# A change to a kernel

A Trainium2 kernel in Tile. Each change is traced through the code before it is run; then its result is given, and at the end why.

## The inputs

From the reference program:

~~~python
D_MODEL = 1024
BATCH = 1
SEQ = 1024
DEPTH = 1
CHUNK = 64
N_META = 16
EPS = 1e-6
POOL_GROUPS = 4
POOL_WINDOWS = (2, 4, 8, 16)
POOL_WIDTH = D_MODEL // 4
POOL_GDIM = POOL_WIDTH // POOL_GROUPS
CONV_WIDTH = D_MODEL // 4
CONV_KSIZE = 31
FOX_HEADS = 8
FOX_HEAD_DIM = 64
FOX_WIDTH = FOX_HEADS * FOX_HEAD_DIM
Q_BLOCK = 128
N_BRANCH = 3
IN_SPLITS = (POOL_WIDTH, CONV_WIDTH, CONV_WIDTH, FOX_WIDTH, FOX_WIDTH, FOX_WIDTH, FOX_HEADS, N_BRANCH * D_MODEL)
N_IN = sum(IN_SPLITS)
N_GROUPS = 4
EXPERTS_PER_GROUP = 4
N_EXPERTS = N_GROUPS * EXPERTS_PER_GROUP
TOP_K = 2
EXPERT_HIDDEN = D_MODEL // 4
MAX_STREAM_OFFSET = 4096
D_RNN = D_MODEL
LRU_BLOCK_W = 256
LRU_BLOCKS = D_RNN // LRU_BLOCK_W
CONV_W = 4
LRU_C = 8.0
MLA_HEADS = 16
V_HEAD = D_MODEL // MLA_HEADS
QK_NOPE = 64
QK_ROPE = 32
QK_HEAD = QK_NOPE + QK_ROPE
Q_LORA = 768
KV_LORA = 256
ROPE_THETA = 10000.0
N_BRANCH_2 = 2
IN_SPLITS_2 = (D_RNN, D_RNN, Q_LORA, KV_LORA, QK_ROPE, N_BRANCH_2 * D_MODEL)
def setup_inputs(seed=0):
    out = dict(first_inputs(seed))
    for name, value in second_inputs(seed + 1).items():
        if name != "x":
            out[name + "_2"] = value
    return out
def setup_inputs(seed=0):
    import zlib
    import numpy as np
    out = dict(_drawn_inputs(seed))
    spreads = {}
    factors = {'router_g_b': 3.791,
     'router_e_b': 6.258,
     'lru_ba_2': 54.642,
     'lru_bx_2': 33.655,
     'q_a_g_2': 4.033,
     'kv_a_g_2': 3.708,
     'q_norm_g_2': 4.871,
     'k_norm_g_2': 4.809,
     'router_group_b_2': 17.303,
     'router_expert_b_2': 13.926}
    for name, (base, spread) in spreads.items():
        noise = np.random.default_rng([zlib.crc32(name.encode()), seed]).standard_normal(out[name].shape)
        drawn = base * np.exp(spread * noise) if base else spread * noise
        out[name] = __import__('jax').numpy.asarray(drawn.astype(out[name].dtype))
    for name, factor in factors.items():
        out[name] = (out[name] * factor).astype(out[name].dtype)
    return out
~~~

## The kernel

This version passes the check below. Parts that the changes do not touch are left out, as marked.

~~~python
from contextlib import ExitStack
import numpy as np
import concourse.bass as bass
import concourse.tile as tile
from concourse import mybir
from concourse._compat import with_exitstack
F32 = mybir.dt.float32
F32R = mybir.dt.float32r
BF = mybir.dt.bfloat16
I32 = mybir.dt.int32
AF = mybir.ActivationFunctionType
OP = mybir.AluOpType
AX = mybir.AxisListType
PSUM = bass.MemoryType.PSUM
DRAM = bass.MemoryType.DRAM
T = 1024
D = 1024
NM = 16
NT = 8
# ... lines 20 to 25 stand in the diff
        nc = self.nc = tc.nc
        self.te, self.ve, self.ac, self.gp, self.sy = nc.tensor, nc.vector, nc.scalar, nc.gpsimd, nc.sync
        ent = ctx.enter_context
        self.cst = ent(tc.tile_pool(name="cst", bufs=1))
        self.slab = ent(tc.tile_pool(name="slab", bufs=1))
        self.psp = ent(tc.tile_pool(name="psp", bufs=8, space=PSUM))
        self.dr = ent(tc.tile_pool(name="dr", bufs=1, space=DRAM))
        ent(tc.manual_schedule())
        self.wq, self.wi, self.wdma, self.wspl = [], 0, 0, 0
        self.wstage, self.wready = {}, {}
        self.LD, self.LS = 3, 1
        self.nsm = 0
# ... lines 38 to 44 stand in the diff
        self.nsm += 1
        return self.cst.tile(shape, dt, name=name or f"c{self.nsm}")
    def s(self, n, dt=F32, tag="sm", bufs=12):
        return self.slab.tile([128, n], dt, name=f"{tag}{n}", tag=f"{tag}{n}", bufs=bufs)
    def d(self, shape, dt, name):
        return self.dr.tile(shape, dt, name=name)
# ... lines 51 to 53 left out
    def w_add(self, loads, n, eng=None, split=True):
        self.wq.append((loads, n, eng, split))
    def w_emit(self, i):
        loads, n, eng, split = self.wq[i]
        st = self.t()
        for dst, src in loads:
# ... lines 60 to 65 left out
        loads, n, eng, split = self.wq[i]
# ... lines 67 to 81 left out
    def w(self):
        self.w_ahead()
        r = self.wready.pop(self.wi)
        self.wi += 1
        return r
# ... lines 87 to 89 left out
    def mm(self, out, lhsT, rhs, start, stop):
        self.te.matmul(out, lhsT, rhs, start=start, stop=stop)
    def consts(self):
        ve, gp, A = self.ve, self.gp, self.A
        jp = self.h(I32)
        gp.iota(jp[:, :128], pattern=[[1, 128]], base=0, channel_multiplier=-1)
        self.idn = self.c([128, 128])
# ... lines 97 to 103 left out
        self.mT1 = self.c([128, 256], BF)
        ve.memset(self.mT1[:, :128], NEG)
        ve.tensor_scalar(self.mT1[:, 128:], jp[:, :128], 0.0, NEG, op0=OP.is_lt, op1=OP.mult)
        self.mQ1 = self.c([128, 128], BF)
        ve.tensor_scalar(self.mQ1, jp[:, :128], 0.0, NEG, op0=OP.is_gt, op1=OP.mult)
        self.mT2 = self.c([128, 256], BF)
# ... lines 110 to 112 left out
        self.mQ2 = self.c([128, 128], BF)
# ... lines 114 to 116 left out
        gp.iota(self.io, pattern=[[1, 128]], base=0, channel_multiplier=0, allow_small_or_imprecise_dtypes=True)
        self.pcol = self.c([128, 1])
        gp.iota(self.pcol, pattern=[[1, 1]], base=0, channel_multiplier=1, allow_small_or_imprecise_dtypes=True)
        self.tid = self.c([128, 16])
        gp.iota(self.tid, pattern=[[1, 8], [0, 2]], base=0, channel_multiplier=0,
                allow_small_or_imprecise_dtypes=True)
        self.one16 = self.c([128, 16, 2])
        ve.memset(self.one16, 0.0)
        self.zero16 = self.c([128, 16, 2])
# ... lines 126 to 128 left out
        for half in range(2):
# ... lines 130 to 137 left out
        self.ones1 = self.c([128, 2])
# ... lines 139 to 143 left out
    def bcast(self, ap, n, tl=None):
        r = self.c([128, n]) if tl is None else tl
        self.gp.dma_start(r[:, :n], bass.AP(tensor=ap.tensor, offset=ap.offset, ap=[[0, 128], [1, n]]))
        return r
    def rstd(self, ss, n, width, rows=128):
        ve = self.ve
# ... lines 150 to 163 left out
    def to_T(self, xs, half, g, uh, ul):
        for k in range(8):
            ps = self.p()
            for i in range(4):
                self.te.transpose(ps[:, i * 128:(i + 1) * 128], xs[i][:, k * 128:(k + 1) * 128], self.idn)
            sl = slice(half * 512, half * 512 + 512)
# ... lines 170 to 176 stand in the diff
        for k in range(nk):
            ks = slice(k * 128, k * 128 + 128)
            for w, us in ((wh, ((uh, 0), (ul, 1))), (wl, ((uh, 0),))):
                for u, j in us:
                    f = k == 0 and w is wh and j == 0
                    e = k == nk - 1 and w is wl
                    self.mm(pa, w[:, ks], u[k][:, 0:512], f, e)
# ... lines 184 to 200 stand in the diff
                n = max(c1 - s0, 256)
                ps = self.p()
                last = j == len(ch) - 1
                self.mm(ps[:, :n], qA[:KM, i * 128:(i + 1) * 128], kA[:KM, s0:s0 + n], True, not last)
# ... lines 205 to 244 stand in the diff
                    c -= 128
                s = self.p()
                ksl = slice(kc, kc + rows)
                qsl = slice(q0 + c, q0 + 512)
                self.mm(s[:rows, c:], kA[:KF, ksl], qA[:KF, qsl], True, False)
                self.mm(s[:rows, c:], kA[:K0, ksl], qB[:K0, qsl], False, False)
                self.mm(s[:rows, c:], kB[:K0, ksl], qA[:K0, qsl], False, not diag)
                if diag:
                    w = 128 + ext
                    self.mm(s[:, c:c + w], self.idb, H["mT"][:, 128 - ext:256], False, True)
                pf, ph, pl = self.h(), self.h(F32R), self.h(F32R)
# ... lines 256 to 277 stand in the diff
            sl = slice(half * 512, half * 512 + 512)
            self.ve.tensor_mul(out[:, sl], y[:, sl], ps)
    def plan_one(self):
# ... lines 281 to 292 stand in the diff
            colt(c0)
        wc = A["w_out_c"][0].rearrange("(k p) c -> p k c", p=128)
        wa = A["w_out_a"][0].rearrange("(k p) c -> p k c", p=128)
        wb = A["w_out_b"][0].rearrange("(k p) c -> p k c", p=128)
        for m in range(8):
            ms = slice(m * 128, m * 128 + 128)
            colt(2312 + 2048 + 128 * m)
            self.w_add([(lambda t: t[:, 0:512].rearrange("p (k c) -> p k c", k=4), wc[:, :, ms])], 512)
        for m in range(8):
            ms = slice(m * 128, m * 128 + 128)
# ... lines 303 to 308 left out
    def u_one(self):
        A = self.A
        self.uh = [self.t(F32R) for _ in range(8)]
        self.ul = [self.t(F32R) for _ in range(8)]
        x = A["x"][0]
        g = self.col(A["norm1_g"][0], 8)
        for half in range(2):
# ... lines 316 to 333 left out
        ps = self.p()
        for k in range(8):
            self.te.transpose(ps[:, k * NM:(k + 1) * NM], mt[:NM, k * 128:(k + 1) * 128], self.idn[:NM, :NM])
        f = self.h()
        self.ve.tensor_tensor(f[:, :128].rearrange("p (k t) -> p k t", k=8),
                              ps[:, :128].rearrange("p (k t) -> p k t", k=8),
# ... lines 340 to 384 stand in the diff
        fb = self.h()
        w, u, l, z, lf = (fb[:, i * n:(i + 1) * n] for i in range(5))
        ve.tensor_scalar(w, x, -1.0, None, op0=OP.mult)
        ve.tensor_tensor(w, w, x, op=OP.min)
        ac.activation(w, w, AF.Exp)
        self.log1p(w, u, l, z)
        ve.tensor_scalar(z, x, 0.0, None, op0=OP.min)
        ve.tensor_sub(lf, z, l)
        fr = self.t()
        lfv = lf.rearrange("p (b h) -> p b h", b=9)
        for b in range(9):
            rows = NM if b == 0 else 128
# ... lines 397 to 409 left out
    def log1p(self, w, u, l, z):
        ve = self.ve
        ve.tensor_scalar(u, w, 1.0, None, op0=OP.add)
        self.ac.activation(l, u, AF.Ln)
        ve.tensor_scalar(u, u, -1.0, None, op0=OP.add)
        ve.tensor_scalar(z, u, 0.0, None, op0=OP.is_equal)
        ve.tensor_add(u, u, z)
        ve.reciprocal(u, u)
        ve.tensor_mul(l, l, u)
# ... lines 419 to 455 stand in the diff
        self.ve.memset(z, 0.0)
        for E, S in self.ES:
            ys = self.ys[E] = self.d([(E + 15) * 128, D], F32, f"ys{E}")
            for b in range(E + S, E + 15):
# ... lines 460 to 491 stand in the diff
        for c in range(2):
# ... lines 493 to 514 left out
        for half in range(2):
# ... lines 516 to 546 left out
        A, ac, ve = self.A, self.ac, self.ve
        pb = self.col(A["pool_b"][0].rearrange("g c -> (g c)"), 2)
        psc = self.col(A["pool_scale"][0], 2)
        self.ya = []
# ... lines 551 to 586 left out
        ac, ve = self.ac, self.ve
        ych = []
        for pr in range(4):
# ... lines 590 to 609 left out
        self.ms = self.d([8, 128, T], F32, "ms1")
# ... lines 611 to 625 left out
        self.ya = self.yb = None
    def ytile(self, W, o, ys, nk):
        wh, wl = W
        pa, pb = self.p(), self.p()
# ... lines 630 to 645 left out
    def mix_out(self, mg, resid, g_ffn, wr_g, wr_e, br_g, br_e, E, tag):
        ac, ve, te = self.ac, self.ve, self.te
        W = [self.w() for _ in range(8)]
# ... lines 649 to 672 left out
        pend = None
        for i in range(8):
# ... lines 675 to 699 left out
            pend = (i, v)
# ... lines 701 to 703 left out
    def route(self, L, E, S, tag):
        ac, ve, te = self.ac, self.ve, self.te
        EG = E // 4
# ... lines 707 to 715 stand in the diff
                return t.rearrange("p (a b c) -> p a b c", b=shape[2], c=shape[3])
            return t
# ... lines 718 to 741 left out
        ve.tensor_tensor(dg, gl, bc(gm, 4), op=OP.subtract)
# ... lines 743 to 753 left out
        ve.scalar_tensor_tensor(es2, oh1, NEG, es, op0=OP.mult, op1=OP.add)
# ... lines 755 to 762 left out
        ve.tensor_scalar(r, d, 1.0, None, op0=OP.add)
# ... lines 764 to 774 left out
        ve.tensor_tensor(Ab, Ak[0], Ak[1], op=OP.add)
# ... lines 776 to 790 left out
        ve.tensor_tensor_scan(oe, n, nov, 0.0, op0=OP.mult, op1=OP.add)
        ve.tensor_sub(ob, oe, nov)
        rk, ov, ex = (mk([128, 16]) for _ in range(3))
# ... lines 794 to 801 left out
        q, rr, bk, t1 = (mk([128, 16]) for _ in range(4))
# ... lines 803 to 808 left out
        ve.tensor_scalar(bk, q, 1.0, None, op0=OP.is_ge)
        ve.tensor_mul(t1, t1, bk)
        ve.tensor_add(bk, ex, t1)
        sl = mk([128, 16])
        ve.scalar_tensor_tensor(sl, bk, 128.0, rr, op0=OP.mult, op1=OP.add)
        slot = sm.tile([128, 16], I32, name="slot", tag="slot", bufs=1)
        ve.tensor_copy(slot, sl)
        ps = self.p()
# ... lines 817 to 836 left out
        ve.tensor_reduce(ei, cmp, axis=AX.X, op=OP.add)
        ve.tensor_scalar(ei, ei, float(E - 1), None, op0=OP.min)
        wf = sm.tile([128, MS, 6], F32, name="wf", tag="wf", bufs=1)
        for kk in range(4):
# ... lines 841 to 844 left out
        ve.tensor_scalar(p4, self.pcol, 4.0, None, op0=OP.mult)
# ... lines 846 to 851 left out
        return dict(cw=cw, slot=slot, idx=idx, wi=wi, E=E, S=S, nr=nr)
# ... lines 853 to 855 left out
        g1 = w1.rearrange("e (p kk k) h -> (e p kk) (k h)", kk=4, k=2)
# ... lines 857 to 877 left out
        ac, ve, te, gp = self.ac, self.ve, self.te, self.gp
        NB = r["E"] + r["S"]
        ys = self.ys[r["E"]]
        X, Hn, HT = {}, {}, {}
# ... lines 882 to 958 left out
        ac, ve, te, gp = self.ac, self.ve, self.te, self.gp
        E, S = r["E"], r["S"]
        g1 = w1.rearrange("e (p kk k) h -> (e p kk) (k h)", kk=4, k=2)
# ... lines 962 to 1016 left out
        gp, ve = self.gp, self.ve
# ... lines 1018 to 1027 left out
    def plan_two(self):
        A = self.A
        wk = A["w_in_2"][0].rearrange("(k p) c -> p k c", p=128)
# ... lines 1031 to 1058 left out
        A, ve = self.A, self.ve
        fg = self.t()
# ... lines 1061 to 1063 left out
        self.uh = [self.t(F32R) for _ in range(8)]
        self.ul = [self.t(F32R) for _ in range(8)]
        for half in range(2):
# ... lines 1067 to 1083 left out
    def lru(self):
        A, ac, ve = self.A, self.ac, self.ve
# ... lines 1086 to 1091 left out
        ve.tensor_tensor(w, w, lam, op=OP.min)
# ... lines 1093 to 1098 left out
        self.yas = self.d([8, 128, T], F32, "yas")
        self.g1s = self.d([8, 128, T], F32, "g1s")
        for hb in range(4):
# ... lines 1102 to 1163 left out
            for j in range(2):
                c = 2 * hb + j
                pa, pb, _ = self.projT(self.w(), self.uh, self.ul)
                g = self.t()
                ac.activation(g[:, 0:512], pa, AF.Sigmoid)
                ac.activation(g[:, 512:1024], pb, AF.Sigmoid)
                self.gp.dma_start(self.g1s[c], g[:, :T])
    def latents(self):
        A, ac, ve = self.A, self.ac, self.ve
        gq = self.col(A["q_a_g_2"][0], 6)
# ... lines 1174 to 1179 stand in the diff
                pa, pb, _ = self.projT(self.w(), self.uh, self.ul)
                hi, lo = self.t(F32R), self.t(F32R)
                if acc is None:
                    acc = self.t()
                for ps, half in ((pa, 0), (pb, 1)):
                    sl = slice(half * 512, half * 512 + 512)
# ... lines 1186 to 1189 left out
                    else:
                        sq = self.h()
                        ac.activation(sq, ps, AF.Square)
                        ve.tensor_add(acc[:, sl], acc[:, sl], sq)
                lst.append((hi, lo))
            ps = self.p()
            for i in range(8):
                self.te.matmul(ps[:, 2 * i:2 * i + 2], acc[:, i * 128:(i + 1) * 128], self.ones1,
# ... lines 1198 to 1210 stand in the diff
                for j, u in ((0, self.uh), (1, self.ul)):
                    self.te.matmul(ps[:, i * 32:(i + 1) * 32], u[k].bitcast(F32)[:, cs],
# ... lines 1213 to 1223 stand in the diff
        ab = self.t()
        an = iter([ab[:, i * 128:(i + 1) * 128] for i in range(8)])
        ang = next(an)
        a3 = lambda t: t.rearrange("p (t i) -> p t i", i=16)
        ve.tensor_tensor(a3(ang), pos[:, :, None].to_broadcast([128, 8, 16]),
                         fr[:, None, :].to_broadcast([128, 8, 16]), op=OP.mult)
        tp = 2 * np.pi
        c1 = 6.28125
# ... lines 1232 to 1234 left out
        for shift in (0.25, 0.0):
# ... lines 1236 to 1245 left out
            ve.tensor_scalar(r, r, 3.1415925, -3.1415925, op0=OP.min, op1=OP.max)
            o = next(an)
# ... lines 1248 to 1266 stand in the diff
        gkc = self.c([128, 1])
        ve.memset(self.qcol, sc)
        self.gp.dma_start(gkc[:64], A["q_norm_g_2"].rearrange("o p -> p o")[0:64])
        ve.tensor_scalar(self.qcol[:64], gkc[:64], sc, None, op0=OP.mult)
# ... lines 1271 to 1273 left out
    def rope(self, x1, x2, tb, o1, o2, a, n):
        ve = self.ve
        tb_ = self.h()
        v = []
        for j in range(4):
            t = tb_[:, j * a * n:(j + 1) * a * n]
            v.append(t.rearrange("p (a n) -> p a n", a=a) if len(x1.shape) == 3 else
                     t.rearrange("p (a h n) -> p a h n", a=x1.shape[1], h=x1.shape[2]))
        for j, x in enumerate((x1, x2, x1, x2)):
# ... lines 1283 to 1301 stand in the diff
                pq, pk = self.p(), self.p()
                for kk in range(6):
                    wh, wl = WQ[kk // 2]
                    o = (kk % 2) * 384
                    uh, ul = self.qc[kk]
# ... lines 1307 to 1312 stand in the diff
                    for u, w in ((uh, wh), (uh, wl), (ul, wh)):
                        self.mm(pk, u[:, cs], w[:, kk * 512:kk * 512 + 512],
                                kk == 0 and u is uh and w is wh, kk == 1 and u is ul)
                rq, rv = self.rq[:, i:i + 1], self.rkv[:, i:i + 1]
                pkv = pk.rearrange("p (h c) -> p h c", h=4)
                ac.activation(qv[:, ii].rearrange("p h c -> p (h c)"), pq[:, :384], AF.Copy, scale=rq)
                ac.activation(kv[:, ii, :, 0:64], pkv[:, :, 0:64], AF.Copy, scale=rv)
                o = (i % 4) * 264
                vhv = vh[i // 4][:, o:o + 264].rearrange("p (h c) -> p h c", h=4)
                vlv = vl[i // 4][:, o:o + 264].rearrange("p (h c) -> p h c", h=4)
# ... lines 1323 to 1330 stand in the diff
            ac.activation(s2.rearrange("p (i h c) -> p i h c", i=2, h=4), kv[:, :, :, 0:64], AF.Square)
            ve.tensor_reduce(sv[:, 1], s2.rearrange("p (i h c) -> p i h c", i=2, h=4), axis=AX.X, op=OP.add)
            ve.tensor_tensor(sv[:, 1], sv[:, 1],
                             self.kss[:, 2 * ip:2 * ip + 2, None].to_broadcast([128, 2, 4]), op=OP.add)
# ... lines 1335 to 1339 left out
            ve.tensor_tensor(kv[:, :, :, 64:96],
                             self.kr[:, 2 * ip:2 * ip + 2, None, :].to_broadcast([128, 2, 4, 32]),
                             rv4[:, 1, :, :, None].to_broadcast([128, 2, 4, 32]), op=OP.mult)
            tb = [t[:, 2 * ip:2 * ip + 2, None, :].to_broadcast([128, 2, 4, 16]) for t in self.rt]
# ... lines 1344 to 1412 stand in the diff
        b1, b2 = {}, {}
        self.ES = ((16, S1), (32, S2))
        self.plan_one()
        self.plan_moe(A["exp_w1"][0], A["exp_w3"][0], A["exp_w2"][0], 16, S1, b1)
        self.plan_two()
        self.plan_moe(A["w_gate_2"][0], A["w_up_2"][0], A["w_down_2"][0], 32, S2, b2)
# ... lines 1419 to 1425 stand in the diff
        self.conv_one()
        self.pool_one()
        self.merge_one()
        self.uh = self.ul = None
# ... lines 1430 to 1480 left out
~~~

## The check

Each version is built for the chip and then run in the instruction-level simulator with its race detector on. The run must end, and the outputs must be finite and agree with the reference within bounds. A version can fail by a data race, a semaphore race, a deadlock, NaN or inf, wrong values, a read of memory that it has not written, or a refusal by the build. The simulator fills memory that was never written with NaN and refuses most reads of bytes that still belong to an earlier tile. Tile gives a tile its slot at its first write; tiles of one tag take their slots in the order in which the code first writes them, while other ready work may be reordered; a deadlock over slots is found when the kernel is built. The race detector takes semaphore waits and drains, with what follows from them, as order. Queue order serves between TensorE's matmuls and transposes, except in the row-tile case below; on another engine it does not order a compute instruction's write after an earlier compute instruction's read, whatever the distance. It also counts as data races, when nothing orders them, two engines on one PSUM bank and 32-partition quadrant, reads included; two matmuls from different row tiles of one tiling mode into one bank and quadrant; and two Pool instructions in which different Q7 cores both read or both write the same 16 partitions, the cores being counted from each operand's start partition. A wait on an engine's compute instruction covers its earlier compute instructions. Most reads of SBUF or PSUM bytes last written under another tensor's name are refused, padding included.

## Change 1, to the kernel above

~~~diff
--- before.py
+++ after.py
@@ -20,6 +20,25 @@
 SLOT = 1056
 NEG = -1.0e30
 EPS = 1e-6
+class Side:
+    def __init__(self, ratio):
+        self.q, self.done, self.unit, self.credit, self.ratio = [], set(), -1, 0.0, ratio
+    def add(self, tag, gen, after=-1):
+        self.q.append((tag, gen, after))
+    def step(self):
+        tag, gen, _ = self.q[0]
+        try:
+            self.credit -= next(gen)
+        except StopIteration:
+            self.q.pop(0)
+            self.done.add(tag)
+    def pull(self, cost):
+        self.credit = min(self.credit + cost * self.ratio, 3000.0)
+        while self.credit > 0 and self.q and self.q[0][2] <= self.unit:
+            self.step()
+    def ensure(self, tag):
+        while tag not in self.done:
+            self.step()
 class Kern:
     def __init__(self, ctx, tc, A, out, dbg=None):
         self.ctx, self.tc, self.A, self.out, self.dbg_out = ctx, tc, A, out, dbg or {}
@@ -38,7 +57,7 @@
     def t(self, dt=F32):
         return self.slab.tile([128, SLOT], dt, name="s4", tag="s4", bufs=39)
     def h(self, dt=F32):
-        return self.slab.tile([128, 512], dt, name="s2", tag="s2", bufs=9)
+        return self.slab.tile([128, 512], dt, name="s2", tag="s2", bufs=12)
     def p(self):
         return self.psp.tile([128, 512], F32, name="ps", tag="ps", bufs=8)
     def c(self, shape, dt=F32, name=None):
@@ -170,7 +189,7 @@
             self.ac.activation(uh[k][:, sl], ps, AF.Copy, scale=g[:, k:k + 1])
             self.ve.scalar_tensor_tensor(ul[k][:, sl], ps, g[:, k:k + 1], uh[k][:, sl],
                                          op0=OP.mult, op1=OP.subtract)
-    def projT(self, W, uh, ul, um=None, nk=8):
+    def projT_g(self, W, uh, ul, um=None, nk=8):
         wh, wl = W
         pa, pb = self.p(), self.p()
         pm = self.p() if um else None
@@ -184,17 +203,26 @@
                     self.mm(pb, w[:, ks], u[k][:, 512:1024], f, e)
                     if um:
                         self.mm(pm[:, :NM], w[:, ks], um[j][:, k * NM:(k + 1) * NM], f, e)
+            yield 1300
         return pa, pb, pm
-    def attn_max(self, H):
+    def projT(self, *a, **k):
+        g = self.projT_g(*a, **k)
+        while True:
+            try:
+                next(g)
+            except StopIteration as e:
+                return e.value
+    def attn_max(self, H, half):
         qA, kA, KM, off = H["qA"], H["kA"], H["KM"], H["off"]
-        mx = self.slab.tile([128, 8, 3], F32, name="mx", tag="mx", bufs=2)
+        mx = self.slab.tile([128, 4, 3], F32, name="mx", tag="mx", bufs=3)
         b1, b2 = off + 384, off + 896
-        self.ve.memset(mx, NEG)
-        for i in range(8):
+        self.gp.memset(mx, NEG)
+        for ii in range(4):
+            i = 4 * half + ii
             end = off + 128 * (i + 1)
             ch = [(0, min(b1, end), 0)]
             if end > b1:
-                ch.append((b1, min(b2, end), b1))
+                ch.append((b1, min(b2, end), min(b1, end - 256)))
             if end > b2:
                 ch.append((b2, end, end - 256))
             for j, (c0, c1, s0) in enumerate(ch):
@@ -205,40 +233,51 @@
                 if last:
                     o = end - 128 - s0
                     self.mm(ps[:, o:o + 128], self.idb, H["mQ"], False, True)
-                self.ve.tensor_reduce(mx[:, i, j:j + 1], ps[:, c0 - s0:c1 - s0], axis=AX.X, op=OP.max)
-            yield
-        m = self.s(8, tag="mm", bufs=2)
+                self.ve.tensor_reduce(mx[:, ii, j:j + 1], ps[:, c0 - s0:c1 - s0], axis=AX.X, op=OP.max)
+                yield n / 2.4
+        m = self.s(4, tag="mm", bufs=3)
         self.ve.tensor_reduce(m, mx, axis=AX.X, op=OP.max)
+        yield 0
         ps = self.p()
-        self.te.transpose(ps[:8, :128], m, self.idn)
-        m8 = self.slab.tile([8, 128], F32R, name="m8", tag="m8", bufs=2)
-        self.ac.activation(m8, ps[:8, :128], AF.Copy, scale=-1.0)
+        self.te.transpose(ps[:4, :128], m, self.idn)
+        m8 = self.slab.tile([4, 128], F32R, name="m8", tag="m8", bufs=3)
+        self.ac.activation(m8, ps[:4, :128], AF.Copy, scale=-1.0)
         r = H["KF"] - 1
-        self.gp.dma_start(qA[r:r + 1, 0:T].rearrange("o (b q) -> o b q", b=8), m8)
-        yield
-    def attn_main(self, H, side):
-        qA, qB, kA, kB, K0, KF, off = (H[x] for x in ("qA", "qB", "kA", "kB", "K0", "KF", "off"))
-        for half in range(2):
+        self.gp.dma_start(qA[r:r + 1, half * 512:half * 512 + 512].rearrange("o (b q) -> o b q", b=4), m8)
+        yield 130
+    def attn_stream(self, units, side, lag=2):
+        pend, later = [], []
+        def pv(it):
+            H, U, half, j, rows, c, ph, pl, first, last = it
+            if first:
+                U["pv"] = self.p()
+            o = U["pv"]
+            vh, vl = H["v"](j)
+            self.mm(o[:66, c:], vh[:rows], ph[:rows, c:512], first, False)
+            self.mm(o[:66, c:], vh[:rows], pl[:rows, c:512], False, False)
+            if first:
+                U["keep"] = (vl, ph)
+            else:
+                self.mm(o[:66, c:], vl[:rows], ph[:rows, c:512], False, False)
+            if last:
+                vl, ph = U.pop("keep")
+                self.mm(o[:66, :], vl, ph, False, True)
+                f = H["done"](half, U.pop("pv"))
+                if f:
+                    later.append([4, f])
+        for u, (tag, geth, half) in enumerate(units):
+            side.unit = u
+            side.ensure(tag)
+            H = geth()
+            qA, qB, kA, kB, K0, KF, off = (H[x] for x in ("qA", "qB", "kA", "kB", "K0", "KF", "off"))
             q0 = 512 * half
             blocks = [(j, off + 128 * j, 128) for j in range(4 * half + 4)]
             if off:
                 blocks.insert(1, (-1, 0, NM))
-            pv = self.p()
-            pend = []
-            def pvs(item, last):
-                j, rows, c, ph, pl = item
-                vh, vl = H["v"](j)
-                first = j == 0
-                self.mm(pv[:66, c:], vh[:rows], ph[:rows, c:512], first, False)
-                self.mm(pv[:66, c:], vh[:rows], pl[:rows, c:512], False, False)
-                if not first:
-                    self.mm(pv[:66, c:], vl[:rows], ph[:rows, c:512], False, False)
-                else:
-                    H["keep"] = (vl, ph)
-            for j, kc, rows in blocks:
-                qs = max(q0, 128 * j)
+            U = {}
+            for n, (j, kc, rows) in enumerate(blocks):
                 diag = j >= 4 * half
-                c = qs - q0
+                c = max(q0, 128 * j) - q0
                 ext = 0
                 if 512 - c < 256:
                     ext = 128
@@ -256,22 +295,23 @@
                 self.ac.activation(pf[:rows, c:], s[:rows, c:], AF.Exp)
                 self.ac.activation(ph[:rows, c:], pf[:rows, c:], AF.Copy)
                 self.ve.tensor_sub(pl[:rows, c:], pf[:rows, c:], ph[:rows, c:])
-                pend.append((j, rows, c, ph, pl))
-                next(side, None)
-                if len(pend) > 1:
-                    pvs(pend.pop(0), False)
-            while pend:
-                pvs(pend.pop(0), False)
-            vl, ph = H["keep"]
-            self.mm(pv[:66, :], vl, ph, False, True)
-            H["done"](half, pv)
+                pend.append((H, U, half, j, rows, c, ph, pl, n == 0, n == len(blocks) - 1))
+                side.pull((512 - c) * 6 / 2.4)
+                while len(pend) > lag:
+                    pv(pend.pop(0))
+                for x in later:
+                    x[0] -= 1
+                while later and later[0][0] <= 0:
+                    later.pop(0)[1]()
+        while pend:
+            pv(pend.pop(0))
+        for x in later:
+            x[1]()
     def attn_evac(self, y, hh, half, pv, rl):
         self.ac.activation(y[hh * 64:hh * 64 + 64, half * 512:half * 512 + 512], pv[:64, :], AF.Copy)
         r = 32 * (2 * hh + half)
-        self.ve.tensor_copy(rl[r:r + 1, :], pv[64:65, :])
-    def attn_norm(self, y, rl, out):
-        rr = self.h()
-        self.ve.reciprocal(rr, rl)
+        self.ac.activation(rl[r:r + 1, :], pv[64:65, :], AF.Copy)
+    def attn_norm(self, y, rr, out):
         for half in range(2):
             ps = self.p()
             self.te.matmul(ps, self.sel[half], rr, start=True, stop=True)
@@ -281,12 +321,21 @@
         A = self.A
         w_in = A["w_in"][0]
         wk = w_in.rearrange("(k p) c -> p k c", p=128)
-        for j in range(4):
-            self.w_add([(lambda t: t[:, :1040].rearrange("p (k c) -> p k c", k=2),
-                         wk[:, 2 * j:2 * j + 2, 1792:2312])], 1040)
+        def vpiece(grp):
+            n, c0 = (264, 1792) if grp == 0 else (256, 2048)
+            for j in range(2):
+                loads = [(lambda t, n=n: t[:, :4 * n].rearrange("p (k c) -> p k c", k=4)[:, :, n - 256:n],
+                          wk[:, 4 * j:4 * j + 4, c0:c0 + 256])]
+                if grp == 0:
+                    loads.append((lambda t, n=n: t[:, :4 * n].rearrange("p (k c) -> p k c", k=4)[:, :, 0:8],
+                                  wk[:, 4 * j:4 * j + 4, 2304:2312]))
+                self.w_add(loads, 4 * n)
+        vpiece(0)
         def colt(c0):
             self.w_add([(lambda t: t[:, :1024].rearrange("p (k c) -> p k c", k=8), wk[:, :, c0:c0 + 128])], 1024)
         for pr in range(4):
+            if pr == 2:
+                vpiece(1)
             colt(1280 + 128 * pr)
             colt(768 + 128 * pr)
         for c0 in (256, 512, 384, 640, 0, 128):
@@ -340,45 +389,45 @@
                               g[:, :, None].to_broadcast([128, 8, NM]), op=OP.mult)
         self.um = [self.c([128, 128], F32R), self.c([128, 128], F32R)]
         self.split(f[:, :128], self.um[0], self.um[1])
-    def v_one(self):
+    def v_one(self, grp):
         A, ve, ac = self.A, self.ve, self.ac
-        W = [self.w() for _ in range(4)]
-        self.vh = [self.t(F32R) for _ in range(5)]
-        self.vl = [self.t(F32R) for _ in range(5)]
-        bf = self.bcast(A["b_forget"][0], 8)
-        fg = self.c([128, 9, 8], name="fg")
-        ve.memset(fg, 0.0)
+        W = [self.w() for _ in range(2)]
+        nc_ = 264 if grp == 0 else 256
+        vh = [self.t(F32R) for _ in range(3)]
+        vl = [self.t(F32R) for _ in range(3)]
+        if grp == 0:
+            self.V = {}
+            bf = self.bcast(A["b_forget"][0], 8)
+            fg = self.c([128, 9, 8], name="fg")
+            ve.memset(fg, 0.0)
+        self.V[grp] = (vh, vl)
         for b in range(9):
             rows = NM if b == 0 else 128
-            p0, p1 = self.p(), self.p()
+            p0 = self.p()
             for k in range(8):
                 if b == 0:
                     uh, ul = self.um[0][:, k * NM:(k + 1) * NM], self.um[1][:, k * NM:(k + 1) * NM]
                 else:
                     cs = slice((b - 1) * 128, b * 128)
                     uh, ul = self.uh[k][:, cs], self.ul[k][:, cs]
-                wh, wl = W[k // 2]
-                o = (k % 2) * 520
+                wh, wl = W[k // 4]
+                o = (k % 4) * nc_
                 for u, w in ((uh, wh), (uh, wl), (ul, wh)):
                     f, e = k == 0 and u is uh and w is wh, k == 7 and u is ul
-                    self.mm(p0[:rows, :260], u, w[:, o:o + 260], f, e)
-                    self.mm(p1[:rows, :260], u, w[:, o + 260:o + 520], f, e)
-            vt, vv = self.vh[b // 2], self.vl[b // 2]
-            o = (b % 2) * 528
-            hv = vt[:rows, o:o + 528].rearrange("p (h c) -> p h c", h=8)
-            lv = vv[:rows, o:o + 528].rearrange("p (h c) -> p h c", h=8)
-            p0v = p0[:rows, :256].rearrange("p (h c) -> p h c", h=4)
-            ac.activation(hv[:, 0:4, 0:64], p0v, AF.Copy)
-            ve.tensor_sub(lv[:, 0:4, 0:64], p0v, hv[:, 0:4, 0:64])
-            f = self.h()
-            ac.activation(f[:rows, 0:4], p0[:rows, 256:260], AF.Copy)
-            ac.activation(f[:rows, 4:264], p1[:rows, :260], AF.Copy)
-            fv = f[:rows, :256].rearrange("p (h c) -> p h c", h=4)
-            ac.activation(hv[:, 4:8, 0:64], fv, AF.Copy)
-            ve.tensor_sub(lv[:, 4:8, 0:64], fv, hv[:, 4:8, 0:64])
-            ve.tensor_copy(hv[:, :, 64:66], self.one16[:rows, 0:8, :])
-            ve.tensor_copy(lv[:, :, 64:66], self.zero16[:rows, 0:8, :])
-            ve.tensor_add(fg[:rows, b, :], f[:rows, 256:264], bf[:rows, :])
+                    self.mm(p0[:rows, :nc_], u, w[:, o:o + nc_], f, e)
+            o = (b % 4) * 264
+            hv = vh[b // 4][:rows, o:o + 264].rearrange("p (h c) -> p h c", h=4)
+            lv = vl[b // 4][:rows, o:o + 264].rearrange("p (h c) -> p h c", h=4)
+            a = 8 if grp == 0 else 0
+            pv = p0[:rows, a:a + 256].rearrange("p (h c) -> p h c", h=4)
+            ac.activation(hv[:, :, 0:64], pv, AF.Copy)
+            ve.tensor_sub(lv[:, :, 0:64], pv, hv[:, :, 0:64])
+            self.gp.tensor_copy(hv[:, :, 64:66], self.one16[:rows, 0:4, :])
+            self.gp.tensor_copy(lv[:, :, 64:66], self.zero16[:rows, 0:4, :])
+            if grp == 0:
+                ve.tensor_add(fg[:rows, b, :], p0[:rows, 0:8], bf[:rows, :])
+        if grp:
+            return
         self.fg = fg
         n = 72
         x = fg.rearrange("p b h -> p (b h)")
@@ -419,37 +468,38 @@
         ve.tensor_mul(l, l, w)
         ve.tensor_mul(z, z, w)
         ve.tensor_add(l, l, z)
-    def qk_one(self, pr):
+    def qk_one(self, pr, Hs):
         ac, ve = self.ac, self.ve
-        Hs = []
+        pa, pb, pm = yield from self.projT_g(self.w(), self.uh, self.ul, self.um)
         for hh in range(2):
-            H = dict(qA=self.t(F32R), qB=self.t(F32R), kA=self.t(F32R), kB=self.t(F32R), K0=64, KM=66, KF=67,
-                     off=NM, mQ=self.mQ1, mT=self.mT1, h=2 * pr + hh)
-            ve.tensor_copy(H["qA"][64:67, :T], self.ones1[64:67, 0:1].to_broadcast([3, T]))
+            h = 2 * pr + hh
+            H = Hs[h] = dict(kA=self.t(F32R), kB=self.t(F32R), K0=64, KM=66, KF=67, off=NM, mQ=self.mQ1, mT=self.mT1)
             ve.tensor_copy(H["kA"][64:67, :1040], self.ones1[64:67, 0:1].to_broadcast([3, 1040]))
-            h = H["h"]
             self.gp.dma_start(H["kA"][64:66, :1040], self.Fd[h])
             def v(j, h=h):
                 b = j + 1
-                o = (b % 2) * 528 + h * 66
-                return self.vh[b // 2][:, o:o + 66], self.vl[b // 2][:, o:o + 66]
+                o = (b % 4) * 264 + (h % 4) * 66
+                vh, vl = self.V[h // 4]
+                return vh[b // 4][:, o:o + 66], vl[b // 4][:, o:o + 66]
             H["v"] = v
-            Hs.append(H)
-        pa, pb, pm = self.projT(self.w(), self.uh, self.ul, self.um)
-        for hh, H in enumerate(Hs):
             rs = slice(hh * 64, hh * 64 + 64)
             for ps, c0, n in ((pm, 0, NM), (pa, NM, 512), (pb, NM + 512, 512)):
                 ac.activation(H["kA"][0:64, c0:c0 + n], ps[rs, :n], AF.Copy)
                 ve.tensor_sub(H["kB"][0:64, c0:c0 + n], ps[rs, :n], H["kA"][0:64, c0:c0 + n])
-        yield Hs
-        pa, pb, _ = self.projT(self.w(), self.uh, self.ul)
-        for hh, H in enumerate(Hs):
+            yield 0
+    def q_one(self, pr, Hs):
+        ac, ve = self.ac, self.ve
+        pa, pb, _ = yield from self.projT_g(self.w(), self.uh, self.ul)
+        for hh in range(2):
+            H = Hs[2 * pr + hh]
+            H["qA"], H["qB"] = self.t(F32R), self.t(F32R)
+            ve.tensor_copy(H["qA"][64:67, :T], self.ones1[64:67, 0:1].to_broadcast([3, T]))
             rs = slice(hh * 64, hh * 64 + 64)
             for ps, c0 in ((pa, 0), (pb, 512)):
                 ac.activation(H["qA"][0:64, c0:c0 + 512], ps[rs, :], AF.Copy, scale=0.125)
                 ve.scalar_tensor_tensor(H["qB"][0:64, c0:c0 + 512], ps[rs, :], 0.125, H["qA"][0:64, c0:c0 + 512],
                                         op0=OP.mult, op1=OP.subtract)
-        yield
+            yield 0
     def make_ys(self):
         self.ys = {}
         z = self.t()
@@ -460,32 +510,46 @@
                 self.gp.dma_start(ys[b * 128:(b + 1) * 128, :], z[:, :D])
     def attn_one(self):
         self.ycs = self.d([4, 128, T], F32, "ycs")
-        none = iter(())
-        Hs = None
-        nxt = None
-        for pr in range(4):
-            if nxt is None:
-                g = self.qk_one(pr)
-                Hs = next(g)
-                for _ in g:
-                    pass
-                for _ in self.attn_max(Hs[0]):
-                    pass
-            y = self.t()
-            rl = self.h()
-            self.ve.memset(rl, 1.0)
-            for hh in range(2):
-                H = Hs[hh]
-                H["done"] = lambda half, pv, hh=hh: self.attn_evac(y, hh, half, pv, rl)
-                if hh == 0:
-                    side = self.attn_max(Hs[1])
-                else:
-                    side = none
-                self.attn_main(H, side)
-                for _ in side:
-                    pass
-            self.attn_norm(y, rl, y)
-            self.gp.dma_start(self.ycs[pr], y[:, :T])
+        Hs, Y = {}, {}
+        def done(half, pv, h):
+            pr, hh = divmod(h, 2)
+            if hh == 0 and half == 0:
+                y, rl = self.t(), self.h()
+                self.gp.memset(rl, 1.0)
+                Y[pr] = (y, rl)
+            y, rl = Y[pr]
+            self.attn_evac(y, hh, half, pv, rl)
+            if hh and half:
+                rr = self.h()
+                self.ve.reciprocal(rr, rl)
+                def fin():
+                    self.attn_norm(y, rr, y)
+                    self.gp.dma_start(self.ycs[pr], y[:, :T])
+                return fin
+        def lazy(f, *a):
+            yield from f(*a)
+        def mx(h, half):
+            yield from self.attn_max(Hs[h], half)
+        for grp in range(2):
+            side = Side(1.0)
+            if grp:
+                self.v_one(1)
+            for pr in (2 * grp, 2 * grp + 1):
+                a = 0 if pr % 2 == 0 else 1
+                side.add(("K", pr), lazy(self.qk_one, pr, Hs), a and 1)
+                side.add(("Q", pr), lazy(self.q_one, pr, Hs), a and 2)
+                for h in (2 * pr, 2 * pr + 1):
+                    for half in range(2):
+                        side.add((h, half), mx(h, half))
+            units = []
+            for h in range(4 * grp, 4 * grp + 4):
+                def geth(h=h):
+                    H = Hs[h]
+                    H["done"] = lambda half, pv: done(half, pv, h)
+                    return H
+                for half in range(2):
+                    units.append(((h, half), geth, half))
+            self.attn_stream(units, side)
     def conv_one(self):
         A, ac, ve = self.A, self.ac, self.ve
         cw = self.c([128, 2, 31])
@@ -707,9 +771,13 @@
         MS = 15
         NB = E + MS
         sm = self.slab
-        def mk(shape, dt=F32, name="rt"):
+        ar = []
+        def mk(shape):
             n = int(np.prod(shape[1:]))
-            t = sm.tile([128, n], dt, name=f"rt{n}", tag=f"rt{n}", bufs=16 if n <= 16 else 8)
+            if not ar or ar[-1][1] + n > SLOT:
+                ar.append([self.t(), 0])
+            t = ar[-1][0][:, ar[-1][1]:ar[-1][1] + n]
+            ar[-1][1] += n
             if len(shape) == 3:
                 return t.rearrange("p (a b) -> p a b", b=shape[2])
             if len(shape) == 4:
@@ -1174,6 +1242,7 @@
         gv = self.col(A["kv_a_g_2"][0], 2)
         self.qc, self.kvc = [], []
         stat = []
+        lt = self.lt = self.t()
         for lst, g, n in ((self.qc, gq, 6), (self.kvc, gv, 2)):
             acc = None
             for c in range(n):
@@ -1198,13 +1267,14 @@
                                start=True, stop=True)
             ss = self.s(8, tag="lt", bufs=2)
             ve.tensor_copy(ss, ps[:, :16].rearrange("p (t o) -> p t o", o=2)[:, :, 0])
-            r = self.c([128, 8])
+            r = lt[:, 1024 + 8 * len(stat):1032 + 8 * len(stat)]
             ve.tensor_copy(r, self.rstd(ss, n * 128, 8))
             stat.append(r)
         self.rq, self.rkv = stat
         wkp = self.w()
         ps = self.p()
-        kp = self.c([128, 8, 32], name="kp")
+        lt = self.lt
+        kp = lt[:, 768:1024].rearrange("p (t c) -> p t c", t=8)
         for i in range(8):
             cs = slice(i * 128, i * 128 + 128)
             for k in range(8):
@@ -1213,11 +1283,12 @@
                                    wkp[:, k * 32:(k + 1) * 32], start=k == 0 and j == 0, stop=k == 7 and j == 1)
         ve.tensor_copy(kp, ps[:, :256].rearrange("p (t c) -> p t c", t=8))
         self.uh = self.ul = None
+        rkt = self.t()
         pos_i = self.s(8, I32, tag="pi", bufs=1)
         self.gp.dma_start(pos_i, A["positions_2"].rearrange("o (t p) -> p (o t)", p=128))
         pos = self.s(8, tag="pf", bufs=1)
         ve.tensor_copy(pos, pos_i)
-        fr = self.c([128, 16])
+        fr = rkt[:, 704:720]
         f = np.float32(10000.0) ** (-np.arange(16, dtype=np.float32) / np.float32(16))
         for i in range(16):
             ve.memset(fr[:, i:i + 1], float(f[i]))
@@ -1248,19 +1319,20 @@
             ac.activation(o, r, AF.Sin)
             tabs.append(o)
         cos, sin = tabs
-        gqn = self.bcast(A["q_norm_g_2"][0], 96)
-        gkn = self.bcast(A["k_norm_g_2"][0], 96)
-        def tab(base, g, o):
-            t = self.c([128, 128])
+        gqn, gkn = rkt[:, 512:608], rkt[:, 608:704]
+        self.bcast(A["q_norm_g_2"][0], 96, gqn)
+        self.bcast(A["k_norm_g_2"][0], 96, gkn)
+        def tab(base, g, o, t):
             ve.tensor_tensor(a3(t), a3(base), g[:, None, o:o + 16].to_broadcast([128, 8, 16]), op=OP.mult)
             return a3(t)
-        self.rt = [tab(cos, gqn, 64), tab(sin, gqn, 80), tab(sin, gqn, 64), tab(cos, gqn, 80)]
-        rk = [tab(cos, gkn, 64), tab(sin, gkn, 80), tab(sin, gkn, 64), tab(cos, gkn, 80)]
-        self.kr = self.c([128, 8, 32], name="kr")
+        tabs4 = ((cos, 64), (sin, 80), (sin, 64), (cos, 80))
+        self.rt = [tab(b, gqn, o, lt[:, j * 128:(j + 1) * 128]) for j, (b, o) in enumerate(tabs4)]
+        rk = [tab(b, gkn, o, rkt[:, j * 128:(j + 1) * 128]) for j, (b, o) in enumerate(tabs4)]
+        self.kr = lt[:, 512:768].rearrange("p (t c) -> p t c", t=8)
         self.rope(kp[:, :, 0:16], kp[:, :, 16:32], rk, self.kr[:, :, 0:16], self.kr[:, :, 16:32], 8, 16)
         q = self.h()
-        ve.tensor_mul(q[:, :256], kp.rearrange("p t c -> p (t c)"), kp.rearrange("p t c -> p (t c)"))
-        self.kss = self.c([128, 8])
+        ve.tensor_mul(q[:, :256], lt[:, 768:1024], lt[:, 768:1024])
+        self.kss = lt[:, 1040:1048]
         ve.tensor_reduce(self.kss, q[:, :256].rearrange("p (t c) -> p t c", t=8), axis=AX.X, op=OP.add)
         self.qcol = self.c([128, 1])
         sc = 96.0 ** -0.5
@@ -1283,19 +1355,19 @@
             ve.tensor_tensor(v[j], x, tb[j], op=OP.mult)
         ve.tensor_tensor(o1, v[0], v[1], op=OP.subtract)
         ve.tensor_tensor(o2, v[2], v[3], op=OP.add)
-    def heads_two(self, g):
+    def heads_two(self, g, G):
         ac, ve = self.ac, self.ve
         WQ = [self.w() for _ in range(3)]
         WV = self.w()
         qt, kt = [], []
         vh, vl = [self.t(F32R) for _ in range(2)], [self.t(F32R) for _ in range(2)]
+        G[g] = (qt, kt, vh, vl)
         for ip in range(4):
             q, k = self.t(), self.t()
             qv = q[:, :768].rearrange("p (i h c) -> p i h c", i=2, h=4)
             kv = k[:, :768].rearrange("p (i h c) -> p i h c", i=2, h=4)
             st = self.s(16, tag="st", bufs=3)
             sv = st.rearrange("p (a i h) -> p a i h", a=2, i=2)
-            sq = self.t()
             for ii in range(2):
                 i = 2 * ip + ii
                 cs = slice(i * 128, i * 128 + 128)
@@ -1307,6 +1379,8 @@
                     for u, w in ((uh, wh), (uh, wl), (ul, wh)):
                         self.mm(pq[:, :384], u[:, cs], w[:, o:o + 384],
                                 kk == 0 and u is uh and w is wh, kk == 5 and u is ul)
+                    if kk % 2:
+                        yield 970
                 for kk in range(2):
                     wh, wl = WV
                     uh, ul = self.kvc[kk]
@@ -1323,8 +1397,10 @@
                 ac.activation(vhv[:, :, 0:64], pkv[:, :, 64:128], AF.Copy, scale=rv)
                 ve.scalar_tensor_tensor(vlv[:, :, 0:64], pkv[:, :, 64:128], rv, vhv[:, :, 0:64],
                                         op0=OP.mult, op1=OP.subtract)
-                ve.tensor_copy(vhv[:, :, 64:66], self.one16[:, 0:4, :])
-                ve.tensor_copy(vlv[:, :, 64:66], self.zero16[:, 0:4, :])
+                self.gp.tensor_copy(vhv[:, :, 64:66], self.one16[:, 0:4, :])
+                self.gp.tensor_copy(vlv[:, :, 64:66], self.zero16[:, 0:4, :])
+                yield 1300
+            sq = self.t()
             ac.activation(sq[:, :768], q[:, :768], AF.Square)
             ve.tensor_reduce(sv[:, 0], sq[:, :768].rearrange("p (i h c) -> p i h c", i=2, h=4), axis=AX.X, op=OP.add)
             s2 = self.h()
@@ -1344,69 +1420,84 @@
             self.rope(qv[:, :, :, 64:80], qv[:, :, :, 80:96], tb, qv[:, :, :, 64:80], qv[:, :, :, 80:96], 8, 16)
             qt.append(qv)
             kt.append(kv)
-        return qt, kt, vh, vl
-    def headT(self, G, hh):
-        qt, kt, vh, vl = G
+            yield 0
+    def headT(self, G, h, half, Hs):
+        qt, kt, vh, vl = G[h // 4]
+        hh = h % 4
         ac, ve = self.ac, self.ve
-        H = dict(qA=self.t(F32R), qB=self.t(F32R), kA=self.t(F32R), kB=self.t(F32R), K0=96, KM=96, KF=97, off=0,
-                 mQ=self.mQ2, mT=self.mT2)
-        ve.tensor_copy(H["kA"][96:97, :T], self.ones1[96:97, 0:1].to_broadcast([1, T]))
-        for half in range(2):
-            sl = slice(half * 512, half * 512 + 512)
-            for src, a, b in ((kt, "kA", "kB"), (qt, "qA", "qB")):
-                ps = self.p()
-                for i in range(4):
-                    j = 4 * half + i
-                    self.te.transpose(ps[:96, i * 128:(i + 1) * 128], src[j // 2][:, j % 2, hh, :], self.idn)
-                if a == "kA":
-                    ac.activation(H[a][:96, sl], ps[:96], AF.Copy)
-                    ve.tensor_sub(H[b][:96, sl], ps[:96], H[a][:96, sl])
-                else:
-                    ac.activation(H[a][:96, sl], ps[:96], AF.Copy, scale=self.qcol[:96])
-                    ve.scalar_tensor_tensor(H[b][:96, sl], ps[:96], self.qcol[:96], H[a][:96, sl],
-                                            op0=OP.mult, op1=OP.subtract)
-                yield H
-        def v(j):
-            o = (j % 4) * 264 + hh * 66
-            return vh[j // 4][:, o:o + 66], vl[j // 4][:, o:o + 66]
-        H["v"] = v
+        if half == 0:
+            H = Hs[h] = dict(qA=self.t(F32R), qB=self.t(F32R), kA=self.t(F32R), kB=self.t(F32R), K0=96, KM=96,
+                             KF=97, off=0, mQ=self.mQ2, mT=self.mT2)
+            ac.activation(H["kA"][96:97, :T], self.ones1[96:97, 0:1].to_broadcast([1, T]), AF.Copy)
+            def v(j):
+                o = (j % 4) * 264 + hh * 66
+                return vh[j // 4][:, o:o + 66], vl[j // 4][:, o:o + 66]
+            H["v"] = v
+        H = Hs[h]
+        sl = slice(half * 512, half * 512 + 512)
+        for src, a, b in ((kt, "kA", "kB"), (qt, "qA", "qB")):
+            ps = self.p()
+            for i in range(4):
+                j = 4 * half + i
+                self.te.transpose(ps[:96, i * 128:(i + 1) * 128], src[j // 2][:, j % 2, hh, :], self.idn)
+            if a == "kA":
+                ac.activation(H[a][:96, sl], ps[:96], AF.Copy)
+                ve.tensor_sub(H[b][:96, sl], ps[:96], H[a][:96, sl])
+            else:
+                ac.activation(H[a][:96, sl], ps[:96], AF.Copy, scale=self.qcol[:96])
+                ve.scalar_tensor_tensor(H[b][:96, sl], ps[:96], self.qcol[:96], H[a][:96, sl],
+                                        op0=OP.mult, op1=OP.subtract)
+            yield 550
     def attn_two(self):
-        ve = self.ve
+        ve, gp = self.ve, self.gp
         self.ms = self.d([8, 128, T], F32, "ms")
-        def ready(G, hh, box):
-            for H in self.headT(G, hh):
-                box["H"] = H
-                yield
-            yield from self.attn_max(box["H"])
-        for g in range(4):
-            G = self.heads_two(g)
-            box = {}
-            for _ in ready(G, 0, box):
-                pass
-            for hh in range(4):
-                H = box["H"]
-                if hh % 2 == 0:
-                    y = self.t()
-                    rl = self.h()
-                    ve.memset(rl, 1.0)
-                H["done"] = lambda half, pv, hh=hh, y=y, rl=rl: self.attn_evac(y, hh % 2, half, pv, rl)
-                nb = {}
-                side = ready(G, hh + 1, nb) if hh < 3 else iter(())
-                self.attn_main(H, side)
-                for _ in side:
-                    pass
-                box = nb
-                if hh % 2:
-                    c = 2 * g + hh // 2
-                    self.attn_norm(y, rl, y)
+        Hs, Y, G = {}, {}, {}
+        def done(half, pv, h):
+            c, hh = divmod(h, 2)
+            if hh == 0 and half == 0:
+                y, rl = self.t(), self.h()
+                gp.memset(rl, 1.0)
+                Y[c] = (y, rl)
+            y, rl = Y[c]
+            self.attn_evac(y, hh, half, pv, rl)
+            if hh and half:
+                rr = self.h()
+                ve.reciprocal(rr, rl)
+                ya, g1 = self.t(), self.t()
+                self.sy.dma_start(ya[:, :T], self.yas[c])
+                self.sy.dma_start(g1[:, :T], self.g1s[c])
+                def fin():
+                    self.attn_norm(y, rr, y)
                     if c == 0:
                         self.dbg("yb2", y[:, :T])
-                    ya, g1 = self.t(), self.t()
-                    self.sy.dma_start(ya[:, :T], self.yas[c])
-                    self.sy.dma_start(g1[:, :T], self.g1s[c])
-                    ve.tensor_mul(y[:, :T], y[:, :T], g1[:, :T])
-                    ve.tensor_add(y[:, :T], y[:, :T], ya[:, :T])
-                    self.gp.dma_start(self.ms[c], y[:, :T])
+                    gp.tensor_tensor(y[:, :T], y[:, :T], g1[:, :T], op=OP.mult)
+                    gp.tensor_tensor(y[:, :T], y[:, :T], ya[:, :T], op=OP.add)
+                    gp.dma_start(self.ms[c], y[:, :T])
+                return fin
+        def unit(h, half):
+            yield from self.headT(G, h, half, Hs)
+            yield from self.attn_max(Hs[h], half)
+        def group(g):
+            for n, x in enumerate(self.heads_two(g, G)):
+                yield x
+            yield from unit(4 * g, 0)
+        side = Side(0.5)
+        units = []
+        for h in range(16):
+            g, hh = divmod(h, 4)
+            if hh == 0:
+                side.add((h, 0), group(g), 8 * g - 2)
+                side.add((h, 1), unit(h, 1), 8 * g - 1)
+            else:
+                for half in range(2):
+                    side.add((h, half), unit(h, half), 2 * (h - 1) + half)
+            def geth(h=h):
+                H = Hs[h]
+                H["done"] = lambda half, pv: done(half, pv, h)
+                return H
+            for half in range(2):
+                units.append(((h, half), geth, half))
+        self.attn_stream(units, side)
     def run(self):
         A = self.A
         S1, S2 = 8, 3
@@ -1419,7 +1510,7 @@
         self.consts()
         self.u_one()
         self.dbg("uT0", self.uh[0].bitcast(F32)[:, :T])
-        self.v_one()
+        self.v_one(0)
         self.attn_one()
         self.make_ys()
         self.dbg("yc0", self.ycs[0])
~~~

### Trace

1. Hunks in order.
- Class `Side`: a queue of generators; no buffers.
- `h()`: tag `s2` grows from 9 to 12 slots. `t()` (tag `s4`) stays at `bufs=39`.
- `projT_g`: yields per k with `pa`, `pb`, `pm` open.
- `attn_max`: per half; `mx` [128,4,3], `m8` [4,128], new `s0`, `mx` memset on Pool.
- `attn_stream`: replaces `attn_main`; carries PV work (lag 2) across units.
- `attn_evac`, `attn_norm`: ScalarE row copy; `rr` passed in.
- `plan_one`, `v_one`: V in two groups, stride 264, three tiles each.
- `qk_one`, `q_one`, `attn_one`: side generators.
- `route.mk`: carved from `s4` tiles.
- `latents`: tables move into `lt` and `rkt` (`s4`).
- `heads_two`, `headT`, `attn_two`: generators; a group's heads are prepared during the previous group.

2. `attn_max` columns. With off=16, i=0: end=144, n=256, mask at o=16. With i=3: end=528, `min(400, 272)`=272, n=256, the reduce takes 128:256, o=128. With i=7: chunks (0,400,0), (400,912,400), (912,1040,784), the last n=256. With off=0, i=3: chunk (384,512,256), so half 0 reads no column past 511, and half 0 of `headT` has written 0:512. The new `min(b1, end - 256)` closes this. The DMA fills row KF-1 in columns `half * 512` onward, four rows of 128, matching `m8`.

3. V pieces. Group 0: n=264, the columns n-256=8 to 264 take 1792:2048, and 0:8 take 2304:2312, the forget columns. So 4*264=1056 columns are all loaded, equal to SLOT. Group 1: n=256 from 2048. `v_one` reads `o = (k % 4) * nc_`, and the V block sits at a=8 or 0. Nine blocks over `b // 4` need tiles 0 to 2. The reader uses `(b % 4) * 264 + (h % 4) * 66` of `self.V[h // 4]`. These agree. The queue order (piece 0, K0, Q0, K1, Q1, piece 1) matches the calls.

4. PSUM. Live at worst: one PV accumulator, one score tile, three banks of `projT_g`, one bank of a max or norm. That is six of eight, so no bank deadlock shows here.

5. `s2`. At the pull, three pending blocks hold six tiles, `keep` one, `rl` one, `rr` one, and a side helper one or two. That is at most eleven of 12.

6. `s4` in `attn_one`. `uh` and `ul` 16, V 6. Q of pair 1 is gated by `a and 2`, and at unit 2 head 0's four tiles have had their last score matmul. So heads hold 8 while Q's projection runs, then 12; `y` 1. That is 31 plus weights, then 35 plus staged weights. The old code held 16+10+6=32 during the same projection and 34 after it, with the same weight queue, so 31 plus weights is known to fit, and 35 leaves four of 39 for staged weights.

7. `latents`. `lt[:, 512:768]` is kr, 768:1024 kp, 1024:1040 the two rstd vectors, 1040:1048 kss, and 0:512 the four tables. Each is written before use (`kp` by the copy from PSUM, `kr` by `rope`, tables by `tab`). `lt` stays live in `attn_two` until the last group is prepared, since `heads_two` reads `self.rt`, `self.kr`, `self.rq` and `self.kss`, which are views of it. That adds one `s4` slot for that span beside the 16 of `qc` and `kvc` (six and two (hi, lo) pairs).

8. `s4` in `attn_two`, group 0. `WQ` is three (wh, wl) pairs and `WV` one: 8 tiles, read up to i=7, because every i loops over all of them. By the end of i=6 the last `q` and `k` are written, giving qt and kt 8, and vh and vl 4. Total 16+1+8+8+4=37, leaving 2 for staged weights. The old figure was 36. The room is nearly gone with nothing else live.

9. Does a later group run with anything else live? `side.add((h, 0), group(g), 8 * g - 2)` lets group 1 start at unit 6 (head 3, half 0), after (3,1) in the queue. Pull credit with ratio 0.5: unit 6 has widths 512, 384, 256, 256, giving about 1760; unit 7 about 4320. One token costs 3*970+1300=4210 and there are eight, 33680. So only about one token of eight is made by the end of unit 7. The rest is forced by `side.ensure(tag)` at unit 8.

10. What is held at that `ensure`? `while len(pend) > lag` leaves unit 7's blocks j=6 and 7 in `pend`; their `pv` calls are written only after the `ensure`. They need group 0's vh[1] and vl[1], and `U["keep"]` needs vl[0]: three tiles. The `y` of heads 2 and 3 is also live, its `fin` not even queued. So at the last `q`, `k` of group 1: 16 (qc, kvc) + 1 (lt) + 8 (WQ, WV) + 8 (qt, kt) + 4 (new vh, vl) + 3 + 1 = 41, before any staged weight. The tag has 39.

11. Can something release a slot first? WQ and WV are released by the matmuls of i=7, which follow i=6's `ac.activation(qv[:, ii]...)` writes. The old V tiles are released by PV matmuls written after the whole group. `ent(tc.manual_schedule())` suggests code order, in which the cycle is closed: the write waits for a PV matmul that stands behind it on TensorE.

12. If ready work were reordered instead, the PV matmuls could free three tiles, leaving 38. But `y` cannot go: `fin` reads `ya` and `g1`, both `s4` tiles first written in code after group 1's. Staged weights come on top; the lines of `w_ahead` are left out, so the exact number is not shown. Two staged pieces would make 40. Relief is thus narrow even then.

13. The weight pair count is checked: the code unpacks `wh, wl = WQ[kk // 2]`, and each half is 768 columns of 4 bytes, so two do not fit in one 1056-column slot. The split lines are left out, but the pair needs two slots.

14. Remaining places. `mk` in `route` packs views into `s4` slots after attention is over; only its lifetime becomes coarser. Pool `tensor_copy` and `tensor_tensor` operands are all SBUF, with no PSUM, as the Trainium skill's PSUM page requires. ScalarE's copy of `pv[64:65]` to row 0, 32, 64 or 96 is a legal PSUM read. `rl` is memset over all rows before the reciprocal.

15. Weighing. Index and layout changes hold. The fault met is slot exhaustion on tag `s4`: preparing group 1 of the second attention while group 0's last two PV blocks and `y` remain unissued needs at least 41 of 39 slots in code order. The forecast is a deadlock over slots found at the build.

Verdict before the run: it deadlocks (chance of passing: 14 in 100).

### Result

The version passed the check.

## Why change 1 passed

A near version read memory that it had not written, or went out of bounds:

~~~text
RuntimeError: Attempt to read data for sbuf tensor s4_14800 (id: 2016) accessed memory that's potentially conflicting with
  - s4_14198 (line 58, id: 1955)
~~~

From that version to this one:

~~~diff
--- before.py
+++ after.py
@@ -223,5 +223,5 @@
             ch = [(0, min(b1, end), 0)]
             if end > b1:
-                ch.append((b1, min(b2, end), b1))
+                ch.append((b1, min(b2, end), min(b1, end - 256)))
             if end > b2:
                 ch.append((b2, end, end - 256))
~~~

The easiest place to break was the second chunk of `attn_max` in the second attention. There `headT` with half 0 writes rows 0:96 of `kA` only in columns 0:512, and `attn_max` for that half runs before half 1 is written.

With off=0 and i=3, b1=384 and end=512. The near version's s0=b1 gives s0=384. `n = max(c1 - s0, 256)` then widens the 128 needed columns to 256, so the matmul reads `kA[:KM, 384:640]`. Columns 512:640 have not yet been written by this tile. The message fits: the line that differs moves only this `kA` read among the SBUF reads, so s4_14800 is taken to be this `kA`, whose read met bytes of the earlier s4_14198. The refusal rule is the checker's.

`min(b1, end - 256)` makes s0=256, so the read is 256:512, all written. The offsets follow: the mask lands at o=128 and the reduction takes 128:256. For i=4, end=640 and s0 stays 384. The third chunk already used `end - 256`.

The passing kernel had the b1 start too, but its `headT` wrote both halves before `attn_max`. With off=16 `qk_one` fills all 1040 columns first.

In the near version the reduction takes only 0:128 of the product, so the extra columns were discarded; the effect on a chip was not run.

The trace in hindsight. Step 11 is false. It says the slot write "waits for a PV matmul that stands behind it on TensorE". The waiting write is `ac.activation(qv[:, ii].rearrange("p h c -> p (h c)"), pq[:, :384], ...)`, a ScalarE instruction. The i=7 matmuls read `qc`, `kvc` and the weights and write fresh `pq`, `pk` banks; they need no new `s4` slot and do not depend on that write. They can run ahead and release the eight `WQ`/`WV` tiles.

Before the last `q`, `k` the trace's own count is 41-2=39, exactly `bufs=39` with staged weights left aside; releasing eight then leaves room. The pending PV matmuls need no new `s4` slot either, but under `manual_schedule` they stay behind the group's work on TensorE. Code order across engines was taken for a dependency.

Step 12 counted only the V release and filled the gap with a supposed two staged pieces. Step 9's "about one token of eight" is false too: `ensure` charges `credit` through `step`, so group 0's forced 33680 leaves it far below zero, the pulls of units 0 to 7 (about 24300 in all) do not bring it back above zero, and the whole of group 1 is forced at unit 8. Step 2 did close the near version's fault.

To carry over. When work is split into halves, check every operand widened to a minimum size against the columns written so far. Before calling a slot deadlock, name the engine of the waiting write and show that each releasing instruction depends on it.
